# A change to a kernel

A Trainium2 kernel in raw Bass. Each change is traced through the code before it is run; then its result is given, and at the end why.

## The inputs

From the reference program:

~~~python
D_MODEL = 1024
BATCH = 1
SEQ = 512
DEPTH = 2
DEC_BATCH = 1
DEC_SEQ = 32
PAST_LEN = 256
CHUNK = 64
NORM_EPS = 1e-6
A_HEADS = 4
A_DK = 128
A_DV = 128
A_W = A_HEADS * A_DV
A_COLS = 4 * A_W + 2 * A_HEADS
FORGET_BIAS_LO = 3.0
FORGET_BIAS_HI = 6.0
B_HEADS = 8
B_KV = 2
B_GROUP = B_HEADS // B_KV
B_HD = 64
B_W = B_HEADS * B_HD
B_COLS = B_W + 2 * B_KV * B_HD
WINDOW = 128
WIN_CHUNKS = WINDOW // CHUNK
NUM_BUCKETS = 32
REL_MAX_DIST = 256
C_HEADS = 8
C_HD = 64
C_W = C_HEADS * C_HD
C_DECAY_LORA = 64
C_AAA_LORA = 64
C_GATE_LORA = 128
C_COLS = 3 * C_W + C_DECAY_LORA + C_AAA_LORA + C_GATE_LORA
GN_EPS = 64e-5
N_BRANCH = 3
IN_COLS = A_COLS + B_COLS + C_COLS + N_BRANCH * D_MODEL
D_FF = -(-8 * D_MODEL // (3 * 256)) * 256
kernel_name = 'hybrid_streaming_encoder_step'
~~~

The reference program's inputs, by name, type and shape:

~~~text
x_prompt: float32 [1, 512, 1024]
x_sample: float32 [1, 32, 1024]
cache_swa_k: float32 [2, 1, 128, 2, 64]
cache_swa_v: float32 [2, 1, 128, 2, 64]
state_mlstm_c: float32 [2, 1, 4, 128, 128]
state_mlstm_n: float32 [2, 1, 4, 128]
state_mlstm_m: float32 [2, 1, 4]
state_rwkv_s: float32 [2, 1, 8, 64, 64]
state_rwkv_shift: float32 [2, 1, 1, 1792]
w_in: float32 [2, 1024, 7688]
norm_mix_pre: float32 [2, 1024]
norm_mix_post: float32 [2, 1024]
norm_ffn_pre: float32 [2, 1024]
norm_ffn_post: float32 [2, 1024]
a_gate_bias: float32 [2, 8]
a_norm: float32 [2, 512]
rel_bias: float32 [32, 8]
b_sinks: float32 [2, 8]
c_mu: float32 [2, 1792]
c_w0: float32 [2, 512]
c_w_w2: float32 [2, 64, 512]
c_a0: float32 [2, 512]
c_w_a2: float32 [2, 64, 512]
c_w_g2: float32 [2, 128, 512]
c_k_k: float32 [2, 512]
c_k_a: float32 [2, 512]
c_r_k: float32 [2, 512]
c_gn_g: float32 [2, 512]
c_gn_b: float32 [2, 512]
w_branch_a: float32 [2, 512, 1024]
w_branch_b: float32 [2, 512, 1024]
w_branch_c: float32 [2, 512, 1024]
w_out: float32 [2, 1024, 1024]
w_ffn_in: float32 [2, 1024, 5632]
w_ffn_out: float32 [2, 2816, 1024]
~~~

## The kernel

This version passes the check below. Parts that the changes do not touch are left out, as marked.

~~~python
import math
from contextlib import ExitStack
import numpy as np
import concourse.bass as bass
from concourse import mybir
P = 128
D = 1024
TP, TS = 512, 32
T = TP + TS
DEPTH = 2
KD = D // P
A_H, A_W = 4, 512
# ... lines 13 to 17 left out
CT = C_COLS // P
# ... lines 19 to 25 left out
NORM_EPS, GN_EPS = 1e-6, 64e-5
# ... lines 27 to 32 stand in the diff
GROUPS = 5
PARAM_ROWS = [("norm_mix_pre", KD), ("norm_mix_post", KD), ("norm_ffn_pre", KD), ("norm_ffn_post", KD),
              ("c_mu", CT), ("state_rwkv_shift", CT), ("a_norm", 4), ("c_w0", 4), ("c_a0", 4), ("c_k_k", 4),
              ("c_k_a", 4), ("c_r_k", 4), ("c_gn_g", 4), ("c_gn_b", 4)]
PARAM_AT, _n = {}, 0
for _name, _rows in PARAM_ROWS:
    PARAM_AT[_name] = _n
    _n += _rows
NPARAM = _n
# ... lines 42 to 91 left out
    at, cols, parts = {}, 0, []
    for k, x in c.items():
        at[k] = (cols, x.shape[1])
        cols += x.shape[1]
        parts.append(x)
    return at, np.concatenate(parts, axis=1).astype(np.float32)
class Count:
    def __init__(self, sem):
        self.sem, self.value, self.seen = sem, 0, {}
    def inc(self, ins, n=1):
        ins.then_inc(self.sem, n)
        self.value += n
    def wait_next(self, eng, who, n=1):
        self.seen[who] = self.seen.get(who, 0) + n
        eng.wait_ge(self.sem, self.seen[who])
# ... lines 107 to 113 left out
class Bank:
# ... lines 115 to 117 left out
        self.empty = {r: Count(sem(f"{name}_emptied_by_{r}")) for r in ("act", "dve")}
        self.last = None
        self.marks = {}
    def claim(self, pe):
        if self.last:
            pe.wait_ge(self.empty[self.last].sem, self.full[self.last].value)
    def filled(self, ins, reader, mark=None):
        self.full[reader].inc(ins)
        self.last = reader
        self.marks[mark] = (self.empty[reader].sem, self.full[reader].value)
    def read(self, eng, reader):
        self.full[reader].wait_next(eng, reader)
    def wait_emptied(self, eng, mark):
        eng.wait_ge(*self.marks[mark])
def weave(items, fillers):
    out, used = [], 0
    for i, item in enumerate(items):
        out.append(item)
        upto = (i + 1) * len(fillers) // len(items)
        out += fillers[used:upto]
        used = upto
    return out
def gate_order():
    return [(b, m) for m in range(KD) for b in range(2)] + [(2, m) for m in range(KD)]
GATES = gate_order()
def make_plan():
    plan = [("load_x",)]
    for l in range(DEPTH):
# ... lines 146 to 156 left out
        for g in range(GROUPS):
# ... lines 158 to 170 stand in the diff
        plan += [("norm_pre", l, 2)]
# ... lines 172 to 177 left out
GEMMS = {"cols_c": "act", "cols_a": "act", "cols_b": "act", "gate": "act", "branch": "dve", "mix": "act",
         "ffn_gate": "dve", "ffn_up": "dve", "ffn_out": "act"}
UNSPLIT = {"branch"}
def view(ap, free, start=0):
    return bass.AP(tensor=ap.tensor, offset=ap.offset + start, ap=[list(ap.ap[0])] + [list(x) for x in free])
def build(nc, a, o):
    F32, F32R = mybir.dt.float32, mybir.dt.float32r
    ALU, ACT, AX = mybir.AluOpType, mybir.ActivationFunctionType, mybir.AxisListType
    plan = make_plan()
# ... lines 187 to 194 left out
        at = base[0]
# ... lines 196 to 198 left out
    def place(name, shape, at, dt=F32):
        n = 4 * int(np.prod(shape[1:]))
        assert at + n <= limit, (name, at + n, limit)
        return nc.alloc_sbuf_tensor_at(name, shape, dt, offset=at)
# ... lines 203 to 205 left out
    prm = fixed("params", [P, DEPTH, NPARAM])
# ... lines 207 to 209 left out
    lora = fixed("lora", [P, 1024])
# ... lines 211 to 214 left out
    stats = fixed("stats", [P, 64])
    s_nat = fixed("c_state_natural", [P, 4, 64])
    s_out = fixed("c_state_out", [P, 4, 64])
# ... lines 218 to 220 left out
    xnh_at = region(2 * 4 * KD * T)
    xh = place("xn_high", [P, KD, T], xnh_at, F32R)
    xl = place("xn_low", [P, KD, T], xnh_at + 4 * KD * T, F32R)
    wraw = fixed("w_raw", [P, NRAW, 8, P])
    wh = fixed("w_high", [P, NSPLIT, 8, P], F32R)
    wl = fixed("w_low", [P, NSPLIT, 8, P], F32R)
    arena = base[0]
    cc_at = arena
    craw_at = (cc_at + 4 * CT * CW + 63) // 64 * 64
    a_work = (craw_at + 4 * 2 * (CW + 1) + 63) // 64 * 64
    acols_at = (limit - 4 * 16 * T) // 64 * 64
    cc = place("c_cols", [P, CT, CW], cc_at)
# ... lines 233 to 235 left out
    def worker(start):
        at = [start]
        def w(name, shape, dt=F32):
            t = place(name, shape, at[0], dt)
            at[0] += (4 * int(np.prod(shape[1:])) + 31) // 32 * 32
            return t
        w.end = lambda: at[0]
        return w
# ... lines 244 to 250 left out
    w = worker(craw_at)
    decay_log, in_rate, kk, scratch, kprime, cum = (w(n, [P, 512]) for n in (
# ... lines 253 to 260 stand in the diff
    rhs_z = w("c_rhs_z", [P, 8, 64])
# ... lines 262 to 267 stand in the diff
    pt0 = w("b_probsT_first", [P, 512])
# ... lines 269 to 273 left out
    assert w.end() <= acols_at + 4 * AQ * T
    w = worker(rest)
# ... lines 276 to 281 stand in the diff
    r_lf, r_f = a_den[:, 0, :], a_den[:, 1, :]
# ... lines 283 to 291 left out
    squares = place("squares", [P, KD, T], acols_at)
    mixed = place("mixed", [P, KD, T], acols_at + 4 * KD * T)
    rstd = place("rstd", [P, T], a_work)
    w = worker(arena)
    hid_h = w("hidden_high", [P, KF, T], F32R)
    hid_l = w("hidden_low", [P, KF, T], F32R)
# ... lines 298 to 304 stand in the diff
    bias_line = w("bias_line", [8, 256])
    table = w("bias_table", [32, 8])
    y_tok = place("y_tokens", [P, 5, D], arena)
    ctx = ExitStack()
    with ctx:
        gp = ctx.enter_context(nc.psum_tensor("psum_products", [P, 4, 512], F32))
        mp = [ctx.enter_context(nc.psum_tensor(f"psum_mixer{i}", [P, 512], F32)) for i in range(4)]
# ... lines 312 to 317 left out
        def C(name, lo=0, n=None):
            at, width = const_at[name]
            return cst[:, at + lo:at + (width if n is None else lo + n)]
        bank = [Bank(f"bank{i}", mp[i], sem) for i in range(4)]
        landed = [count(f"weights_landed{i}") for i in range(NRAW)]
        high_ready, low_ready = count("w_high_ready"), count("w_low_ready")
        products = count("products_done")
        emptied = {r: count(f"products_emptied_by_{r}") for r in ("act", "dve")}
        xn_part, xh_ready, xl_ready = count("xn_ready"), count("xn_high_ready"), count("xn_low_ready")
        sq_ready = count("squares_ready")
        chains = {e: count(f"{e}_steps") for e in ("act", "dve", "pe", "pool")}
        ld_const, ld_x, ld_prm, ld_layer = (count(n) for n in ("consts_in", "x_in", "params_in", "layer_in"))
# ... lines 330 to 332 left out
        def flow(name):
            if name not in flows:
                flows[name] = count(name)
            return flows[name]
        units = [s for s in plan if s[0] in GEMMS]
        unit_no = {s: i for i, s in enumerate(units)}
        split_no, unsplit_no, n_split, n_unsplit = {}, {}, 0, 0
# ... lines 340 to 356 left out
        def unit_parts(s):
            kind, l = s[0], s[1]
            def cols(src, c0, n=P, m0=0, rows=None):
                v = src[l] if rows is None else src[l, rows[0]:rows[1]]
                nk = v.shape[0] // P
                return ((slice(0, P), slice(0, nk), slice(m0, m0 + n)),
                        v[:, c0:c0 + n].rearrange("(k p) m -> p k m", p=P))
            if kind == "cols_c":
                return [cols(a["w_in"], OFF_C + s[2] * P)]
            if kind == "cols_a":
                if s[2] < 16:
                    return [cols(a["w_in"], s[2] * P)]
                return [cols(a["w_in"], 4 * A_W, A_H, 0), cols(a["w_in"], 4 * A_W + A_H, A_H, 32)]
            if kind == "cols_b":
                if s[2] < 4:
                    return [cols(a["w_in"], OFF_B + s[2] * 64, 64, 0), cols(a["w_in"], OFF_B + 256 + s[2] * 64, 64, 64)]
                return [cols(a["w_in"], OFF_B + s[2] * P)]
            if kind == "gate":
                return [cols(a["w_in"], OFF_G + s[2] * D + s[3] * P)]
            if kind == "branch":
                c0 = s[3] * P
                if s[2] == 1:
                    v = a["w_branch_b"][l].rearrange("(v m d) n -> v d m n", v=2, d=64)
                    return [((slice(64 * i, 64 * i + 64), slice(0, 4), slice(0, P)), v[i, :, :, c0:c0 + P])
                            for i in range(2)]
                return [cols(a["w_branch_a" if s[2] == 0 else "w_branch_c"], c0)]
            if kind == "mix":
                return [cols(a["w_out"], s[2] * P)]
            if kind == "ffn_gate":
                return [cols(a["w_ffn_in"], s[2] * P)]
            if kind == "ffn_up":
                return [cols(a["w_ffn_in"], D_FF + s[2] * P)]
            k0 = 8 * s[3]
            return [cols(a["w_ffn_out"], s[2] * P, rows=(k0 * P, min(k0 + 8, KF) * P))]
# ... lines 391 to 397 left out
        def pair_view(pair, lo=0, hi=P):
            return gp[lo:hi, 2 * pair:2 * pair + 2, 0:HALF]
        def halves(ap):
            return ap.rearrange("p (b n) -> p b n", b=2)
        def c_group(g):
            return (P, P * g, 2, 64) if g < 4 else (TS, TP + 1, 1, TS)
        def gv(t, n):
            return t[:, 0:4 * n].rearrange("p (f n) -> p f n", n=n)
# ... lines 406 to 410 left out
        def _(pe):
            def mm(out, lhsT, rhs, start=True, stop=True):
                return pe.matmul(out, lhsT, rhs, start=start, stop=stop, skip_group_check=True)
# ... lines 414 to 417 left out
            def gemm(s, rh=None, rl=None, rhs=None, first=True, last=True, cut=HALF, wait_k=False, k0=0, nk=8, spare=False,
# ... lines 419 to 425 left out
                if s in split_no:
                    slot = split_no[s] % NSPLIT
                    if ks[0] == 0:
                        pe.wait_ge(low_ready.sem, split_no[s] + 1)
                else:
                    at, value = landed_at[s]
                    slot = unit_no[s] % NRAW
                    if ks[0] == 0:
                        pe.wait_ge(landed[at].sem, value)
                if first and ks[0] == 0 and tile_no[key] >= 2:
                    _, r, t = tiles[order[tile_no[key] - 2]]
                    pe.wait_ge(emptied[r].sem, t)
# ... lines 438 to 466 left out
            def fill(steps):
                if unit_at[0] < len(units):
                    s = units[unit_at[0]]
# ... lines 470 to 493 stand in the diff
                    b.claim(pe)
# ... lines 495 to 498 left out
                for k in range(KD):
# ... lines 500 to 505 stand in the diff
                bank[0].filled(pe.transpose(mp[0][0:2 * CT, 0:P], shift_out[:], C("ident")), "act")
            def c_prep(l, g):
                n, at, nch, L = c_group(g)
# ... lines 509 to 537 left out
            def heads():
                for p in range(4):
                    for q in range(2):
                        yield 2 * p + q, p, q
# ... lines 542 to 601 left out
            def c_chain(l, g, c):
# ... lines 603 to 617 left out
                flow("c_state").wait_next(pe, "pe")
# ... lines 619 to 645 left out
                for h, p, q in heads():
                    out = mp[3][64 * q:64 * q + 64, p * L:(p + 1) * L]
                    mm(out, vt[r, h * 64:(h + 1) * 64], b_rk[r, h, 1, 0:L], start=False, stop=False)
# ... lines 649 to 677 stand in the diff
                    flow("a_rows").wait_next(pe, "pe")
# ... lines 679 to 815 left out
            for s in plan:
                kind = s[0]
# ... lines 818 to 824 stand in the diff
                elif kind in ("cols_c", "cols_a", "cols_b", "gate", "ffn_gate", "ffn_up", "branch"):
                    if kind == "branch" and s[3] == 0:
                        if s[2] == 0:
                            flow("a_h").wait_next(pe, "pe")
# ... lines 829 to 845 stand in the diff
                    pe.wait_ge(flow("x_new").sem, KD * 2 * DEPTH)
# ... lines 847 to 852 stand in the diff
                if kind in GEMMS:
                    unit_at[0] += 1
        @block.scalar
        def _(act):
            step = Lane(act, chains["act"])
            def fn(out, in_, f, **kw_):
                return act.activation(out, in_, f, **kw_)
            def split_high(n):
                if n >= n_split:
                    return
                s = split_units[n]
                if n >= NSPLIT:
                    act.wait_ge(products.sem, unit_no[split_units[n - NSPLIT]] + 1)
                at, value = landed_at[s]
                act.wait_ge(landed[at].sem, value)
                nk = nk_of(s)
                high_ready.inc(fn(wh[:, n % NSPLIT, 0:nk], wraw[:, unit_no[s] % NRAW, 0:nk], ACT.Copy))
            def product_done(s):
# ... lines 871 to 892 stand in the diff
                            bias=C("scalars", 0, 1)), bank[b].empty["act"])
                step(fn(rstd[:], rstd[:], ACT.Exp, scale=-0.5), flow("rstd"))
# ... lines 895 to 922 left out
            def c_prep(l, g):
                n, at, nch, L = c_group(g)
                if g == 0:
# ... lines 926 to 932 stand in the diff
                        ins = fn(gv(dst, n)[:, f, :], mp[b][:, f * n:(f + 1) * n], ACT.Tanh, scale=0.5,
                                 bias=half_w0a0[:, l, 4 * b + f:4 * b + f + 1])
# ... lines 935 to 968 left out
            def c_chain(l, g, c):
                n, at, nch, L = c_group(g)
# ... lines 971 to 993 stand in the diff
                if j < 16:
                    step(fn(halves(acols[:, (j + AQ) % 16, :]), pair_view(pair), ACT.Copy), emptied["act"])
# ... lines 996 to 999 left out
            def cols_b(s):
# ... lines 1001 to 1074 left out
            def gate(s):
                l, b, m = s[1:]
# ... lines 1077 to 1096 stand in the diff
                    norm_pre(*s[1:])
                elif kind == "norm_post":
# ... lines 1099 to 1105 left out
                elif kind == "gate":
                    gate(s)
# ... lines 1108 to 1113 stand in the diff
                        act.wait_ge(flow("hidden").sem, KF * s[1] + s[2] - 1)
                    step(fn(halves(ffn_t[:, s[2] % 2, :]), pair_view(pair), ACT.Tanh, scale=0.5), flow("ffn_tanh"))
                elif kind == "ffn_up":
                    act.wait_ge(emptied["dve"].sem, tiles[s][2])
                    step(fn(hid_h[:, s[2], :], ffn_p[:, s[2] % 2, :], ACT.Copy), flow("hidden_high"))
                elif kind == "ffn_out":
# ... lines 1120 to 1137 stand in the diff
            step = Lane(dve, chains["dve"])
            tt, stt, ts = dve.tensor_tensor, dve.scalar_tensor_tensor, dve.tensor_scalar
            MUL, ADD, SUB, MAX, MIN = ALU.mult, ALU.add, ALU.subtract, ALU.max, ALU.min
            def product_done(s):
# ... lines 1142 to 1156 stand in the diff
                if w_ == 0:
# ... lines 1158 to 1191 left out
            def c_prep(l, g):
                n, at, nch, L = c_group(g)
                r4 = cc[:, 0:4, at:at + n]
                k4 = cc[:, 4:8, at:at + n]
                v4 = cc[:, 8:12, at:at + n]
                f4 = lambda t: t[:, 0:4 * n]
                if g == 0:
                    dve.wait_ge(flow("a_state_stored").sem, 96 * (l + 1))
# ... lines 1200 to 1207 stand in the diff
                step(dve.tensor_tensor_scan(f4(cum), mask[:, 0:4 * n], f4(decay_log), 0.0, MUL, ADD))
                step(tt(f4(decay_log), f4(cum), f4(decay_log), SUB), flow("c_cum"))
# ... lines 1210 to 1263 left out
            def c_chain(l, g, c):
# ... lines 1265 to 1270 left out
                    step(dve.tensor_copy(stats[0:1, 61:62], stats[0:1, 61:62]), flow("c_state"))
                r = slice(64 * c, 64 * c + L)
                cur = (2 * g + c) % 2
# ... lines 1274 to 1277 left out
                bank[2].read(dve, "dve")
# ... lines 1279 to 1298 stand in the diff
                step(dve.tensor_copy(r_lf[q, :], r_nm[32:36, :]))
# ... lines 1300 to 1398 left out
            def branch(s):
# ... lines 1400 to 1402 left out
                    dve.wait_ge(flow("b_stored").sem, 96 * (l + 1))
# ... lines 1404 to 1411 stand in the diff
                flow("hidden_high").wait_next(dve, "dve")
                step(tt(hid_l[:, j, :], ffn_p[:, j % 2, :], hid_h[:, j, :].bitcast(F32), SUB), flow("hidden"))
            for s in plan:
# ... lines 1415 to 1445 left out
                elif kind == "store_y":
                    for t in range(5):
                        n, at = group(t)
# ... lines 1449 to 1458 stand in the diff
        @block.sync
        def _(sp):
            with nc.allow_non_contiguous_dma(reason="small vectors"):
# ... lines 1462 to 1476 stand in the diff
                h0 = bias_dram
                for hh in range(2):
                    for t in range(4):
                        head = 4 * (t // 2) + 2 * (t % 2) + hh
                        src = bass.AP(tensor=h0.tensor, offset=h0.offset + head * 64 * 256 + 63, ap=[[255, 64], [1, KEYS]])
                        put(bias_in, bias_p[64 * hh:64 * hh + 64, t, :], src)
                for kv in range(2):
                    for m in range(4):
# ... lines 1485 to 1504 stand in the diff
                    kind, l = s[0], s[1] if len(s) > 1 else 0
                    if kind in GEMMS and unit_no[s] + NRAW - 1 < len(units):
                        load_unit(units[unit_no[s] + NRAW - 1])
                    if kind == "norm_pre" and s[2] == 0:
                        sp.wait_ge(sq_ready.sem, KD * (4 * l + 1))
                        put(flow("x_kept"), x_dram, x[:].rearrange("p k t -> p (k t)"))
                        if l > 0:
                            sp.wait_ge(products.sem, unit_no[("mix", l - 1, 0)] + 1)
# ... lines 1513 to 1527 left out
                    if kind == "c_shift_out":
                        flow("shift_rows").wait_next(sp, "sp")
# ... lines 1530 to 1536 stand in the diff
                    if kind == "mix" and s[2] == 0:
                        sp.wait_ge(products.sem, unit_no[s] + 1)
                        sp.wait_ge(flow("x_kept").sem, 16 * (l + 1))
                        put(flow("x_back"), x[:].rearrange("p k t -> p (k t)"), x_dram)
                    if kind == "a_chunk_out" and s[2] in (3, 4):
                        pre = "p" if s[2] == 3 else "s"
                        bank[2].wait_emptied(sp, ("a_state", l, s[2]))
# ... lines 1544 to 1547 left out
                        if s[2] == 3:
                            sp.wait_ge(done.sem, done.value)
                            put(flow("a_state_in"), cn[:, :, 0:P], a["state_mlstm_c"][l, 0].rearrange("h k v -> k h v"))
                            put(flow("a_state_in"), ncol[:], a["state_mlstm_n"][l, 0].rearrange("h k -> k h"))
                    if kind == "a_finish":
                        flow("a_h").wait_next(sp, "sp")
                        sp.wait_ge(flow("x_kept").sem, 16 * (l + 1))
                        put(flow("b_cache_in"), kcache[:], a["cache_swa_k"][l, 0].rearrange("t v d -> t (v d)"))
                        put(flow("b_cache_in"), vcache[:], a["cache_swa_v"][l, 0].rearrange("t v d -> t (v d)"))
                    if kind == "b_values":
                        bank[2].wait_emptied(sp, ("b_values", l))
# ... lines 1559 to 1563 left out
                        sp.wait_ge(flow("b_cache_in").sem, 32 * (l + 1))
# ... lines 1565 to 1568 left out
                for t in range(5):
                    bank[2 * (t % 2)].wait_emptied(sp, ("y", t, 0))
                    bank[2 * (t % 2) + 1].wait_emptied(sp, ("y", t, 1))
# ... lines 1572 to 1575 left out
                for c in (stored, flow("shift_stored"), flow("c_state_stored"), flow("a_state_stored"), flow("b_stored")):
                    sp.wait_ge(c.sem, c.value)
# ... lines 1578 to 1611 left out
~~~

## The check

Each version is built for the chip and then run in the instruction-level simulator with its race detector on. The run must end, and the outputs must be finite and agree with the reference within bounds. A version can fail by a data race, a semaphore race, a deadlock, NaN or inf, wrong values, a read of memory that it has not written, or a refusal by the build. The simulator fills memory that was never written with NaN and refuses most reads of bytes that still belong to an earlier tile.

## Change 1, to the kernel above

~~~diff
--- before.py
+++ after.py
@@ -27,6 +27,7 @@
 HALF = T // 2
 SPLIT_C = 256
 CW = TP + 1 + TS
+Y_CUT = 273
 KEYS = WINDOW + CHUNK
 KEYS_S = WINDOW + TS
 NRAW, NSPLIT = 3, 2
@@ -158,13 +159,15 @@
             c += [("c_prep", l, g), ("c_gram", l, g)]
             c += [("c_level", l, g, k) for k in range(1, 6 if g < 4 else 5)]
             c += [("c_chain", l, g, k) for k in range(2 if g < 4 else 1)]
-            c += [("c_finish", l, g)]
+            c += [("c_state_out", l, g)] if g >= 3 else []
         products = []
         for b, m in GATES[:2 * KD]:
             products += [("gate", l, b, m), ("branch", l, b, m)]
         plan += weave(c, products)
-        for b, m in GATES[2 * KD:]:
-            plan += [("gate", l, b, m), ("branch", l, b, m)]
+        finish = [("c_gate_in", l)] + [("c_variance", l, f) for f in range(4)]
+        finish += [("c_rsqrt", l)] + [("c_finish", l, f) for f in range(4)]
+        plan += weave(finish, [("gate", l, 2, m) for m in range(KD)])
+        plan += [("branch", l, 2, m) for m in range(KD)]
         plan += [("merge_split", l)]
         plan += [("mix", l, m) for m in range(KD)]
         plan += [("norm_post", l, 1)]
@@ -253,8 +256,8 @@
         "c_decay_log", "c_in_rate", "c_kk", "c_scratch", "c_kprime", "c_cum"))
     kap_r = w("c_kappa_r", [P, 4, 2, P])
     tanh_w = w("c_tanh_w", [64, P])
-    sig_g = w("c_sig_g", [P, P])
     vt, kt, bt = (w(n, [P, 512]) for n in ("c_v_tokens", "c_k_tokens", "c_b_tokens"))
+    a_rb_at = w.end()
     a_rb = w("c_a_rb", [P, 8, 2, 64])
     b_rk = w("c_b_rk", [P, 8, 2, 64])
     inv, invT, w_lev, neg_z = (t[:].rearrange("p (h t) -> p h t", t=64) for t in (scratch, kk, in_rate, kprime))
@@ -262,6 +265,7 @@
     state = w("c_state", [P, 2, 4, 64])
     diag = w("c_block_diagonal", [P, 3, 8, P])
     a_bd, w_bd, invT_bd = diag[:, 0], diag[:, 1], diag[:, 2]
+    bh_at = w.end()
     bh = w("b_heads", [P, 4, T])
     rest = (w.end() + 63) // 64 * 64
     w = worker(rest)
@@ -276,6 +280,13 @@
     gate_t = w("gate_tanh", [P, 2, T])
     prod = w("gate_product", [P, 2, T])
     assert w.end() <= acols_at + 4 * AQ * T
+    w = worker(craw_at)
+    y_dev = w("c_y_deviation", [P, 4, CW])
+    y_rn = w("c_y_rsqrt", [P, 4, CW])
+    y_sq = w("c_y_squares", [P, 2, CW])
+    assert w.end() <= a_rb_at
+    gate_c = place("gate_tanh_c", [P, KD, T], a_rb_at)
+    assert a_rb_at + 4 * KD * T <= bh_at
     w = worker(a_work)
     r_li, r_m, r_g, r_in, r_nm, r_wk = (w(n, [P, T]) for n in ("a_li", "a_m", "a_g", "a_inter", "a_negm", "a_wk"))
     a_den = w("a_den", [P, 4, T])
@@ -298,7 +309,7 @@
     ffn_t = w("ffn_tanh", [P, 2, T])
     ffn_p = w("ffn_product", [P, 2, T])
     ffn_y = place("ffn_y", [P, KD, T], xnh_at)
-    sq2 = place("squares_ffn", [P, KD, T], arena)
+    sq2 = place("squares_ffn", [P, KD, T], xnh_at + 4 * KD * T)
     w = worker(arena)
     x_tok = w("x_tokens", [P, 5, D])
     prm_rows = w("param_rows", [P, DEPTH, P])
@@ -470,24 +481,23 @@
                     if s[0] in ("cols_c", "gate") or (s[0] == "branch" and s[3] > 0):
                         product(s, steps)
             def sum_squares(src):
-                bank[0].claim(pe)
-                bank[1].claim(pe)
-                for k in range(KD):
-                    sq_ready.wait_next(pe, "pe")
-                    for b in range(2):
-                        last = mm(mp[b][:, 0:HALF], C("ones"), src[:, k, b * HALF:(b + 1) * HALF],
-                                  start=(k == 0), stop=(k == KD - 1))
-                        if k == KD - 1:
-                            bank[b].filled(last, "act")
+                for k in range(sums_done[0], KD):
+                    sum_step(src, k)
+                sums_done[0] = 0
+            sums_done = [0]
+            def sum_step(src, k):
+                if k == 0:
+                    bank[0].claim(pe)
+                    bank[1].claim(pe)
+                sq_ready.wait_next(pe, "pe")
+                for b in range(2):
+                    last = mm(mp[b][:, 0:HALF], C("ones"), src[:, k, b * HALF:(b + 1) * HALF],
+                              start=(k == 0), stop=(k == KD - 1))
+                    if k == KD - 1:
+                        bank[b].filled(last, "act")
+                sums_done[0] = k + 1
             def load_x():
-                pe.wait_ge(ld_const.sem, 32)
-                pe.wait_ge(ld_prm.sem, 16 * DEPTH * len(PARAM_ROWS))
-                bank[0].claim(pe)
-                for l in range(DEPTH):
-                    last = pe.transpose(mp[0][:, l * P:l * P + NPARAM], prm_rows[0:NPARAM, l, :], C("ident")[0:NPARAM, 0:NPARAM])
-                bank[0].filled(last, "act")
-                bank[1].claim(pe)
-                bank[1].filled(mm(mp[1][0:8, 0:256], table[:], C("bucket_hot")[0:32]), "dve")
+                pe.wait_ge(ld_const.sem, 16)
                 pe.wait_ge(ld_x.sem, 16 * 5)
                 for k in range(KD):
                     b = bank[2 + k % 2]
@@ -500,6 +510,13 @@
                     last = pe.transpose(mp[0][:, k * TS:(k + 1) * TS], x_tok[0:TS, 4, k * P:(k + 1) * P],
                                         C("ident")[0:TS, 0:TS])
                 bank[0].filled(last, "act")
+                pe.wait_ge(ld_prm.sem, 16 * (1 + DEPTH * len(PARAM_ROWS)))
+                bank[0].claim(pe)
+                for l in range(DEPTH):
+                    last = pe.transpose(mp[0][:, l * P:l * P + NPARAM], prm_rows[0:NPARAM, l, :], C("ident")[0:NPARAM, 0:NPARAM])
+                bank[0].filled(last, "act")
+                bank[1].claim(pe)
+                bank[1].filled(mm(mp[1][0:8, 0:256], table[:], C("bucket_hot")[0:32]), "dve")
             def c_shift_out():
                 flow("shift_cols").wait_next(pe, "pe")
                 bank[0].claim(pe)
@@ -649,29 +666,31 @@
                     last = mm(out, neg_z[r, h, :], a_rb[r, h, 1, 0:L], start=False)
                 bank[3].filled(last, "act", ("c_y", l, g, c))
                 fill(4)
-            def c_finish(l, g):
-                n, at, nch, L = c_group(g)
-                y = cc[:, 0:4, at:at + n]
-                bank[0].claim(pe)
-                bank[3].wait_emptied(pe, ("c_y", l, g, nch - 1))
-                bank[0].filled(mm(mp[0][:, 0:4 * n], C("headones"), y), "dve")
-                bank[1].claim(pe)
-                flow("c_gate_in").wait_next(pe, "pe")
-                for f in range(4):
-                    last = mm(mp[1][:, f * n:(f + 1) * n], lora[:, 512 + f * P:512 + (f + 1) * P], sig_g[:, 0:n])
-                bank[1].filled(last, "act")
+            def c_state_out(l, g):
+                flow("c_state").wait_next(pe, "pe")
+                cur = 0 if g == 3 else 1
+                bank[3].claim(pe)
+                for h, p, q in heads():
+                    last = mm(mp[3][64 * q:64 * q + 64, p * 64:(p + 1) * 64], state[64 * q:64 * q + 64, cur, p, :],
+                              C("ident")[64 * q:64 * q + 64, 64 * q:64 * q + 64])
+                bank[3].filled(last, "act", ("c_state", l, g))
+            def over_sequence(first, weights, src, reader, mark=None):
+                for b in range(2):
+                    bank[first + b].claim(pe)
+                    c0, c1 = (0, Y_CUT) if b == 0 else (Y_CUT, CW)
+                    bank[first + b].filled(mm(mp[first + b][:, 0:c1 - c0], weights, src[:, c0:c1]), reader, mark)
+            def c_variance(l, f):
+                if f == 0:
+                    bank[3].wait_emptied(pe, ("c_state", l, 4))
+                over_sequence(0, C("headones"), cc[:, f, :], "dve")
                 fill(3)
-                bank[2].claim(pe)
                 flow("c_dev_sq").wait_next(pe, "pe")
-                bank[2].filled(mm(mp[2][:, 0:4 * n], C("headones"), scratch[:, 0:4 * n]), "act")
-                if g >= 3:
-                    flow("c_state").wait_next(pe, "pe")
-                    cur = 0 if g == 3 else 1
-                    bank[3].claim(pe)
-                    for h, p, q in heads():
-                        last = mm(mp[3][64 * q:64 * q + 64, p * 64:(p + 1) * 64], state[64 * q:64 * q + 64, cur, p, :],
-                                  C("ident")[64 * q:64 * q + 64, 64 * q:64 * q + 64])
-                    bank[3].filled(last, "act", ("c_state", l, g))
+                over_sequence(2, C("headones"), y_sq[:, f % 2, :], "act", ("c_var", l, f))
+            def c_finish(l, f):
+                if f == 0:
+                    flow("c_gate_in").wait_next(pe, "pe")
+                over_sequence(2 * (f % 2), lora[:, 512 + f * P:512 + (f + 1) * P], cc[:, 13, :], "dve")
+                fill(2)
             def a_chunk(l, g):
                 n, at = group(g)
                 if g == 0:
@@ -818,7 +837,7 @@
                 if kind == "load_x":
                     load_x()
                 elif kind == "norm_pre":
-                    sum_squares(squares if s[2] == 0 or s[2] == 2 else sq2)
+                    sum_squares(squares)
                     first_user["norm"] = True
                 elif kind == "norm_post":
                     sum_squares(squares if s[2] == 1 else sq2)
@@ -829,17 +848,21 @@
                         elif s[2] == 1:
                             bank[0].wait_emptied(pe, ("b_out", s[1], 8))
                         else:
-                            flow("c_h").wait_next(pe, "pe", GROUPS)
+                            flow("c_h").wait_next(pe, "pe")
                     product(s)
                 elif kind == "merge_split":
                     pass
                 elif kind == "mix":
                     gemm(s, rh=xh, rl=xl, wait_k=s[2] == 0)
+                    if s[2]:
+                        sum_step(squares, s[2] - 1)
                 elif kind == "ffn_out":
                     l, m, q = s[1:]
                     if m == 0 and q == 0:
                         flow("hidden").wait_next(pe, "pe", KF)
                     gemm(s, rh=hid_h, rl=hid_l, k0=8 * q, nk=nk_of(s), first=q == 0, last=q == 2)
+                    if q == 0 and m:
+                        sum_step(sq2, m - 1)
                 elif kind == "c_shift_out":
                     c_shift_out()
                 elif kind == "store_y":
@@ -847,6 +870,8 @@
                     store_y()
                 else:
                     {"c_prep": c_prep, "c_gram": c_gram, "c_level": c_level, "c_chain": c_chain, "c_finish": c_finish,
+                     "c_state_out": c_state_out, "c_gate_in": lambda l: None, "c_rsqrt": lambda l: None,
+                     "c_variance": c_variance,
                      "a_rows": lambda l: None, "a_rows_exp": lambda l: None, "a_chunk": a_chunk,
                      "a_chunk_out": a_chunk_out, "a_finish": a_finish, "b_values": b_values,
                      "b_chunk": b_chunk}[kind](*s[1:])
@@ -871,22 +896,25 @@
                 act.wait_ge(products.sem, unit_no[s] + 1)
                 return tiles[s[:3] if s[0] == "ffn_out" else s][0]
             def load_x():
-                act.wait_ge(ld_const.sem, 32)
-                bank[0].read(act, "act")
-                step(fn(prm[:, :, :], mp[0][:, 0:DEPTH * P].rearrange("p (l n) -> p l n", n=P)[:, :, 0:NPARAM], ACT.Copy),
-                     bank[0].empty["act"])
                 for k in range(1, KD, 2):
                     bank[3].read(act, "act")
                     step(fn(x[:, k, 0:TP], mp[3][:], ACT.Copy), bank[3].empty["act"])
                 bank[0].read(act, "act")
                 step(fn(x[:, :, TP:T], mp[0][:, 0:KD * TS].rearrange("p (k n) -> p k n", n=TS), ACT.Copy), bank[0].empty["act"])
+                bank[0].read(act, "act")
+                step(fn(prm[:, :, :], mp[0][:, 0:DEPTH * P].rearrange("p (l n) -> p l n", n=P)[:, :, 0:NPARAM], ACT.Copy),
+                     bank[0].empty["act"])
+                act.wait_ge(ld_const.sem, 16)
                 flow("x_even").wait_next(act, "act", 4)
+            l_first = [0]
             def norm(src, sq, which):
-                for k in range(KD):
-                    if which in ("x", "x_new"):
-                        if which == "x_new":
-                            flow("x_new").wait_next(act, "act")
+                for k in range(KD if src is x else 0):
+                    if which == "x_new":
+                        flow("x_new").wait_next(act, "act")
                     sq_ready.inc(fn(sq[:, k, :], src[:, k, :], ACT.Square))
+                    if l_first[0] == 0:
+                        split_high(0)
+                    l_first[0] += 1
                 for b in range(2):
                     bank[b].read(act, "act")
                     step(fn(rstd[:, b * HALF:(b + 1) * HALF], mp[b][:, 0:HALF], ACT.Ln, scale=1.0 / D,
@@ -926,7 +954,6 @@
                     act.wait_ge(flow("c_col").sem, CT * (l + 1))
                     act.wait_ge(flow("a_state_stored").sem, 96 * (l + 1))
                 step(fn(tanh_w[:, 0:n], cc[0:64, 12, at:at + n], ACT.Tanh), flow("c_tanh_w"))
-                step(fn(sig_g[:, 0:n], cc[:, 13, at:at + n], ACT.Tanh, scale=0.5), flow("c_sig_raw"))
                 for b, dst, name in ((0, decay_log, "c_lw"), (1, in_rate, "c_la")):
                     bank[b].read(act, "act")
                     for f in range(4):
@@ -971,23 +998,27 @@
                 bank[3].read(act, "act")
                 step(fn(cc[:, 0:4, at + c * L:at + c * L + L], mp[3][:, 0:4 * L].rearrange("p (f t) -> p f t", t=L),
                         ACT.Copy), bank[3].empty["act"])
-            def c_finish(l, g):
-                n, at, nch, L = c_group(g)
+            def c_state_out(l, g):
+                bank[3].read(act, "act")
+                before = 2 * l + g - 3
+                if before:
+                    act.wait_ge(flow("c_state_stored").sem, 16 * before)
+                step(fn(s_out[:, :, :], mp[3][:, 0:256].rearrange("p (f t) -> p f t", t=64), ACT.Copy),
+                     bank[3].empty["act"])
+            def c_gate_in(l):
+                step(fn(cc[:, 13, :], cc[:, 13, :], ACT.Tanh, scale=0.5), flow("c_gate_tanh"))
+            def c_variance(l, f):
                 flow("c_dev").wait_next(act, "act")
-                step(fn(scratch[:, 0:4 * n], kk[:, 0:4 * n], ACT.Square), flow("c_dev_sq"))
-                bank[1].read(act, "act")
-                step(fn(cum[:, 0:4 * n], mp[1][:, 0:4 * n], ACT.Copy), bank[1].empty["act"])
-                bank[2].read(act, "act")
-                step(fn(kprime[:, 0:4 * n], mp[2][:, 0:4 * n], ACT.Ln, scale=1.0 / 64, bias=C("scalars", 1, 1)),
-                     bank[2].empty["act"])
-                step(fn(kprime[:, 0:4 * n], kprime[:, 0:4 * n], ACT.Exp, scale=-0.5), flow("c_gn_r"))
-                if g >= 3:
-                    bank[3].read(act, "act")
-                    before = 2 * l + g - 3
-                    if before:
-                        act.wait_ge(flow("c_state_stored").sem, 16 * before)
-                    step(fn(s_out[:, :, :], mp[3][:, 0:256].rearrange("p (f t) -> p f t", t=64), ACT.Copy),
-                         bank[3].empty["act"])
+                if f >= 2:
+                    bank[3].wait_emptied(act, ("c_var", l, f - 2))
+                step(fn(y_sq[:, f % 2, :], y_dev[:, f, :], ACT.Square), flow("c_dev_sq"))
+                for b in range(2):
+                    bank[2 + b].read(act, "act")
+                    c0, c1 = (0, Y_CUT) if b == 0 else (Y_CUT, CW)
+                    step(fn(y_rn[:, f, c0:c1], mp[2 + b][:, 0:c1 - c0], ACT.Ln, scale=1.0 / 64, bias=C("scalars", 1, 1)),
+                         bank[2 + b].empty["act"])
+            def c_rsqrt(l):
+                step(fn(y_rn[:], y_rn[:], ACT.Exp, scale=-0.5), flow("c_gn_r"))
             def cols_a(s):
                 l, j = s[1:]
                 pair = product_done(s)
@@ -1077,20 +1108,20 @@
                 i = GATES.index((b, m))
                 if i == 0:
                     act.wait_ge(flow("b_stored").sem, 96 * (l + 1))
-                if i >= 2:
+                if 2 <= i < 2 * KD:
                     act.wait_ge(emptied["dve"].sem, tiles[("branch", l) + GATES[i - 2]][2])
                 pair = product_done(s)
-                step(fn(halves(gate_t[:, i % 2, :]), pair_view(pair), ACT.Tanh, scale=0.5), emptied["act"])
+                dst = gate_c[:, m, :] if b == 2 else gate_t[:, i % 2, :]
+                step(fn(halves(dst), pair_view(pair), ACT.Tanh, scale=0.5), emptied["act"])
             def merge_split(l):
                 for k in range(KD):
                     flow("merged").wait_next(act, "act")
                     xh_ready.inc(fn(xh[:, k, :], merged[:, k, :], ACT.Copy, scale=0.5))
             split_units = [s for s in units if s in split_no]
-            split_high(0)
             for s in plan:
                 kind = s[0]
-                if s in split_no:
-                    split_high(split_no[s] + 1)
+                if kind in GEMMS and unit_no[s] + 1 < len(units) and units[unit_no[s] + 1] in split_no:
+                    split_high(split_no[units[unit_no[s] + 1]])
                 if kind == "load_x":
                     load_x()
                 elif kind == "norm_pre":
@@ -1108,6 +1139,7 @@
                 elif kind == "mix":
                     pair = product_done(s)
                     step(fn(halves(mixed[:, s[2], :]), pair_view(pair), ACT.Copy), emptied["act"])
+                    sq_ready.inc(fn(squares[:, s[2], :], mixed[:, s[2], :], ACT.Square))
                 elif kind == "ffn_gate":
                     pair = product_done(s)
                     if s[2] >= 2:
@@ -1120,18 +1152,20 @@
                     if s[3] == 2:
                         pair = product_done(s)
                         step(fn(halves(ffn_y[:, s[2], :]), pair_view(pair), ACT.Copy), emptied["act"])
+                        sq_ready.inc(fn(sq2[:, s[2], :], ffn_y[:, s[2], :], ACT.Square))
                 elif kind == "store_y":
                     for t in range(5):
                         n, at = group(t)
                         b = bank[2 * (t % 2) + 1]
                         b.read(act, "act")
                         step(fn(y_tok[0:n, t, 512:1024], b.t[0:n, :], ACT.Copy), b.empty["act"])
-                elif kind == "branch":
+                elif kind == "branch" or kind == "c_finish":
                     pass
                 else:
                     {"c_shift_out": c_shift_out, "c_prep": c_prep, "c_gram": c_gram, "a_rows_exp": a_rows_exp,
+                     "c_state_out": c_state_out, "c_gate_in": c_gate_in, "c_variance": c_variance, "c_rsqrt": c_rsqrt,
                      "a_chunk_out": a_chunk_out, "c_level": c_level, "c_chain": c_chain,
-                     "c_finish": c_finish, "a_rows": a_rows, "a_chunk": a_chunk, "a_finish": a_finish,
+                     "a_rows": a_rows, "a_chunk": a_chunk, "a_finish": a_finish,
                      "b_values": b_values, "b_chunk": b_chunk, "merge_split": merge_split}[kind](*s[1:])
         @block.vector
         def _(dve):
@@ -1142,15 +1176,15 @@
                 dve.wait_ge(products.sem, unit_no[s] + 1)
                 return tiles[s][0]
             def load_x():
-                dve.wait_ge(ld_const.sem, 32)
-                bank[1].read(dve, "dve")
-                step(dve.tensor_copy(bias_line[:], mp[1][0:8, 0:256]), bank[1].empty["dve"])
-                step(dve.tensor_copy(stats[0:1, 61:62], bias_line[0:1, 0:1]), flow("bias_line"))
+                step(dve.memset(stats[:], 0.0))
                 for k in range(0, KD, 2):
                     bank[2].read(dve, "dve")
                     step(dve.tensor_copy(x[:, k, 0:TP], mp[2][:]), bank[2].empty["dve"])
                     step(dve.tensor_copy(stats[0:1, 61:62], stats[0:1, 61:62]), flow("x_even"))
-                step(dve.memset(stats[:], 0.0))
+                dve.wait_ge(ld_const.sem, 16)
+                bank[1].read(dve, "dve")
+                step(dve.tensor_copy(bias_line[:], mp[1][0:8, 0:256]), bank[1].empty["dve"])
+                step(dve.tensor_copy(stats[0:1, 61:62], bias_line[0:1, 0:1]), flow("bias_line"))
             def norm_pre(l, w_):
                 g0 = PARAM_AT["norm_mix_pre" if w_ == 0 else "norm_ffn_pre"]
                 flow("rstd").wait_next(dve, "dve")
@@ -1200,8 +1234,6 @@
                     step(dve.memset(diag[:], 0.0))
                 step(tt(gv(kk, n), k4, view(prm[:, l, PARAM_AT["c_k_k"]:], [[1, 4], [0, n]]), MUL),
                      flow("c_kk_raw"))
-                flow("c_sig_raw").wait_next(dve, "dve")
-                step(ts(sig_g[:, 0:n], sig_g[:, 0:n], 0.5, 0.5, MUL, ADD), flow("c_gate_in"))
                 bank[0].wait_emptied(dve, ("c_lw", l, g))
                 step(ts(f4(decay_log), f4(decay_log), C1, C1, MUL, ADD))
                 mask = C("scan64") if L == 64 else C("scan32")
@@ -1279,20 +1311,30 @@
                 nxt = state[:, 1 - cur]
                 step(tt(nxt, state[:, cur], mp[2][:, 0:256].rearrange("p (f i) -> p f i", i=64), ADD), bank[2].empty["dve"])
                 step(tt(nxt, nxt, view(cum[:], [[n, 4], [0, 64]], c * L + L - 1), MUL), flow("c_state"))
-            def c_finish(l, g):
-                n, at, nch, L = c_group(g)
-                f4 = lambda t: t[:, 0:4 * n]
-                y4, v4 = cc[:, 0:4, at:at + n], cc[:, 8:12, at:at + n]
-                par = lambda name: view(prm[:, l, PARAM_AT[name]:], [[1, 4], [0, n]])
-                bank[0].read(dve, "dve")
-                step(stt(out=gv(kk, n), in0=gv(mp[0], n), scalar=-1.0 / 64, in1=y4, op0=MUL, op1=ADD), bank[0].empty["dve"])
+            def c_gate_in(l):
+                flow("c_gate_tanh").wait_next(dve, "dve")
+                step(ts(cc[:, 13, :], cc[:, 13, :], 0.5, 0.5, MUL, ADD), flow("c_gate_in"))
+            def c_variance(l, f):
+                for b in range(2):
+                    bank[b].read(dve, "dve")
+                    c0, c1 = (0, Y_CUT) if b == 0 else (Y_CUT, CW)
+                    step(stt(out=y_dev[:, f, c0:c1], in0=mp[b][:, 0:c1 - c0], scalar=-1.0 / 64, in1=cc[:, f, c0:c1],
+                             op0=MUL, op1=ADD), bank[b].empty["dve"])
                 step(dve.tensor_copy(stats[0:1, 61:62], stats[0:1, 61:62]), flow("c_dev"))
-                flow("c_gn_r").wait_next(dve, "dve")
-                step(tt(f4(kk), f4(kk), f4(kprime), MUL))
-                step(tt(gv(kk, n), gv(kk, n), par("c_gn_g"), MUL))
-                step(tt(gv(kk, n), gv(kk, n), par("c_gn_b"), ADD))
-                step(tt(gv(kk, n), gv(kk, n), v4, ADD))
-                step(tt(y4, gv(kk, n), gv(cum, n), MUL), flow("c_h"))
+            def c_finish(l, f):
+                if f == 0:
+                    flow("c_gn_r").wait_next(dve, "dve")
+                d = y_dev[:, f, :]
+                gain, offset = (prm[:, l, PARAM_AT[name] + f:PARAM_AT[name] + f + 1] for name in ("c_gn_g", "c_gn_b"))
+                step(stt(out=d, in0=d, scalar=gain, in1=y_rn[:, f, :], op0=MUL, op1=MUL))
+                step(stt(out=d, in0=d, scalar=offset, in1=cc[:, 8 + f, :], op0=ADD, op1=ADD))
+                for b in range(2):
+                    bk = 2 * (f % 2) + b
+                    bank[bk].read(dve, "dve")
+                    c0, c1 = (0, Y_CUT) if b == 0 else (Y_CUT, CW)
+                    step(tt(cc[:, f, c0:c1], y_dev[:, f, c0:c1], mp[bk][:, 0:c1 - c0], MUL), bank[bk].empty["dve"])
+                if f == 3:
+                    step(dve.tensor_copy(stats[0:1, 61:62], stats[0:1, 61:62]), flow("c_h"))
             def a_rows(l):
                 dve.wait_ge(emptied["act"].sem, tiles[("cols_a", l, 16)][2])
                 q = slice(0, 4)
@@ -1404,8 +1446,8 @@
                 pair = product_done(s)
                 dve.wait_ge(emptied["act"].sem, tiles[("gate", l, b, m)][2])
                 dst = merged[:, m, :] if b == 0 else prod[:, i % 2, :]
-                step(stt(out=halves(dst), in0=halves(gate_t[:, i % 2, :]), scalar=1.0, in1=pair_view(pair), op0=ADD, op1=MUL),
-                     emptied["dve"])
+                gate_ = gate_c[:, m, :] if b == 2 else gate_t[:, i % 2, :]
+                step(stt(out=halves(dst), in0=halves(gate_), scalar=1.0, in1=pair_view(pair), op0=ADD, op1=MUL), emptied["dve"])
                 if b:
                     step(tt(merged[:, m, :], merged[:, m, :], dst, ADD), flow("merged") if b == 2 else None)
             def hidden_low(j):
@@ -1449,10 +1491,12 @@
                         b = bank[2 * (t % 2)]
                         b.read(dve, "dve")
                         step(dve.tensor_copy(y_tok[0:n, t, 0:512], b.t[0:n, :]), b.empty["dve"])
-                elif kind in ("cols_a", "cols_b", "gate", "mix", "ffn_out", "c_shift_out", "a_rows_exp"):
+                elif kind in ("cols_a", "cols_b", "gate", "mix", "ffn_out", "c_shift_out", "a_rows_exp", "c_state_out",
+                              "c_rsqrt"):
                     pass
                 else:
                     {"c_prep": c_prep, "c_gram": c_gram, "c_level": c_level, "c_chain": c_chain, "c_finish": c_finish,
+                     "c_gate_in": c_gate_in, "c_variance": c_variance,
                      "a_chunk_out": a_chunk_out,
                      "a_rows": a_rows, "a_chunk": a_chunk, "a_finish": a_finish, "b_values": b_values,
                      "b_chunk": b_chunk}[kind](*s[1:])
@@ -1462,15 +1506,29 @@
                 def put(c, dst, src):
                     c.inc(sp.dma_start(dst, src), 16)
                 put(ld_const, cst[:], consts_dram)
-                put(ld_const, table[:], a["rel_bias"])
+                for t in range(4):
+                    put(ld_x, x_tok[:, t, :], a["x_prompt"][0, t * P:(t + 1) * P, :])
+                put(ld_x, x_tok[0:TS, 4, :], a["x_sample"][0])
+                put(ld_prm, table[:], a["rel_bias"])
                 for l in range(DEPTH):
                     for name, rows in PARAM_ROWS:
                         src = a[name][l] if name != "state_rwkv_shift" else a[name][l, 0, 0]
                         at = PARAM_AT[name]
                         put(ld_prm, prm_rows[at:at + rows, l, :], src.rearrange("(r c) -> r c", c=P))
-                for t in range(4):
-                    put(ld_x, x_tok[:, t, :], a["x_prompt"][0, t * P:(t + 1) * P, :])
-                put(ld_x, x_tok[0:TS, 4, :], a["x_sample"][0])
+                def free_raw(u):
+                    s = units[u]
+                    if s in split_no:
+                        sp.wait_ge(low_ready.sem, split_no[s] + 1)
+                    else:
+                        sp.wait_ge(products.sem, unit_no[s] + 1)
+                def load_unit(s):
+                    u = unit_no[s]
+                    if u >= NRAW:
+                        free_raw(u - NRAW)
+                    for (ps, ks_, ms), src in unit_parts(s):
+                        put(landed[u % NRAW], wraw[ps, u % NRAW, ks_, ms], src)
+                for s in units[0:NRAW - 1]:
+                    load_unit(s)
                 flow("bias_line").wait_next(sp, "sp")
                 put(bias_out, bias_dram.rearrange("h (q n) -> h q n", n=256), view(bias_line[:], [[0, 64], [1, 256]]))
                 bias_out.wait_next(sp, "sp", 16)
@@ -1485,20 +1543,6 @@
                         src = bass.AP(tensor=h0.tensor, offset=h0.offset + (4 * kv + m) * 64 * 256 + 63,
                                       ap=[[255, TS], [1, KEYS_S]])
                         put(bias_in, bias_s[TS * m:TS * m + TS, kv, :], src)
-                def free_raw(u):
-                    s = units[u]
-                    if s in split_no:
-                        sp.wait_ge(low_ready.sem, split_no[s] + 1)
-                    else:
-                        sp.wait_ge(products.sem, unit_no[s] + 1)
-                def load_unit(s):
-                    u = unit_no[s]
-                    if u >= NRAW:
-                        free_raw(u - NRAW)
-                    for (ps, ks_, ms), src in unit_parts(s):
-                        put(landed[u % NRAW], wraw[ps, u % NRAW, ks_, ms], src)
-                for s in units[0:NRAW - 1]:
-                    load_unit(s)
                 def vec(ap):
                     return ap.rearrange("(n u) -> n u", u=1)
                 for s in plan:
@@ -1530,7 +1574,7 @@
                         for i, name in enumerate(("p_rwkv_shift", "s_rwkv_shift")):
                             put(flow("shift_stored"), o[name][l, 0, 0].rearrange("(r c) -> r c", c=P),
                                 shift_rows[CT * i:CT * i + CT, :])
-                    if kind == "c_finish" and s[2] >= 3:
+                    if kind == "c_state_out":
                         bank[3].wait_emptied(sp, ("c_state", l, s[2]))
                         put(flow("c_state_stored"),
                             o["p_rwkv_s" if s[2] == 3 else "s_rwkv_s"][l, 0].rearrange("(p q) i j -> (q i) p j", q=2), s_out[:])
~~~

### Trace

1. The hunks, in order.
- Constants: `Y_CUT = 273`.
- Plan: `c_finish` per group goes. `c_state_out` is added at g 3 and 4. Then come `c_gate_in`, 4 `c_variance`, `c_rsqrt` and 4 `c_finish`, woven with 8 gates, then 8 branches.
- SBUF: `sig_g` goes; `y_dev`, `y_rn`, `y_sq` at `craw_at`; `gate_c` at `a_rb_at`; `sq2` moves onto `xl`.
- PE: `sum_step`, reordered `load_x`, new c functions over banks 0-3, `sum_step` inside `mix` and `ffn_out`, `c_h` waited once.
- ACT: `load_x` order, squares moved into `mix`/`ffn_out`, `split_high` timing, c functions, `gate_c`.
- DVE: `stats` memset first, `c_sig_raw` wait removed, c functions, `branch` reads `gate_c`.
- SP: x loads before parameters, `table` counted on `ld_prm`, first two `load_unit` calls before the bias DMAs, `c_state_out` store.

2. Space of the overlays. `craw_at` holds six 2048-byte tiles (12288), `kap_r` 4096, `tanh_w` 512 and three 2048-byte tiles, so `a_rb_at` is 23040 bytes on. `y_dev` and `y_rn` take 8720 each, padded to 8736; `y_sq` takes 4360, padded to 4384. The sum is 21856, under 23040. `gate_c` takes 4*8*544 = 17408. Behind `a_rb_at` stand 4096, 4096, 2048 (`rhs_z`), 2048 (`state`) and 12288 (`diag`), 24576 before `bh_at`. Both asserts hold.

3. Can `gate_c` overwrite `state` or `diag` while they are read? The weave has 10 items and 8 gates, cumulative 0,1,2,3,4,4,5,6,7,8, so gate (2,0) follows `c_variance(l,0)`. ACT writes it after its own `c_state_out`, whose `bank[3].read` follows the PE reads of `state`. The Trainium skill says matmuls complete in program order, so earlier PE reads of `a_rb` and `diag` are over. The last DVE write of `state` increments `c_state`, which PE awaited. This closes.

4. Can `y_dev`, `y_rn` or `y_sq` meet old readers? DVE writes `y_dev` after `bank[0].read`, filled after PE's `bank[3].wait_emptied(pe, ("c_state", l, 4))`. ACT's own reads precede that emptying. `y_rn` covers `cum`, last read by DVE in the state update that increments `c_state`; PE and then ACT are behind it. `y_sq` lies on the token tiles, read only before `c_state_out` by printed users.

5. Removed per-group waits: does the next group's `c_prep` start too soon? The last chain matmul reads `neg_z`, which is `kprime`, and `a_rb`. DVE's early write in the next group is only `kk`; its later writes follow `bank[0].wait_emptied(dve, ("c_lw", l, g))`. That emptying follows a PE matmul issued after the chain. `kk` is `invT`; the printed tail does not read it, and the state product DVE has read from bank 2 follows the solve that would. ACT writes `decay_log` and `in_rate` after `bank[3].read` of the chain output. The removed `c_sig_raw` wait is covered by that `c_lw` wait.

6. Column 512 of `cc` is now read: group 4 starts at `TP + 1` = 513, but the new code spans 0..544. Who writes it? The raw tile is `CW + 1` = 546 wide: shift, 512, shift, 32. A difference over neighbours gives exactly 545 columns, column 512 included. The writing lines are left out, so this is not proved. Each new operation is columnwise, so a finite value there harms no other column.

7. Banks in the new c phase. `c_variance` f fills 0 and 1 for DVE (273 and 272 columns, each inside 512), DVE empties both and raises `c_dev`; ACT squares, raises `c_dev_sq`; PE fills 2 and 3 for ACT. At f=2 ACT waits mark `("c_var", l, 0)`, already emptied by itself, and that emptying follows PE's read of `y_sq` slot 0. `c_finish` uses banks 0,1 at f=0, 2,3 at f=1 and repeats; `claim` uses the last reader, so DVE or ACT has emptied each. `c_gn_r`, `c_gate_in` and `c_h` are each raised and awaited once a layer. The arithmetic is (y-mean)*gain*rsqrt, plus offset and v, times gate, as before.

8. Sums in `mix`: ACT at unit m raises `sq_ready`; PE after gemm m runs `sum_step(squares, m-1)`. First trip m=1 gives k=0 and claims banks 0,1; m=7 gives k=6; `norm_post` does k=7 and resets. `ffn_out` does the same at q=0, when m-1 has been copied. Thus 8 increments per norm and 32 a layer, matching SP's `KD * (4 * l + 1)`. `norm` skips squares unless `src is x`; the calling lines are left out. `squares` at mix 0 follows a product with `wait_k`, so `merged` has been consumed. `sq2` on `xl` follows an `ffn_out` product, after all readers of `xl`; it no longer lies on the hidden tiles.

9. `split_high`: unit 0 is split in the first norm. Each later split unit is split at its predecessor's step; at a branch the next gate is split. It waits for the split unit two back, which is already earlier in PE order. SP loads unit u+2 at step u and frees slot u-1, so the weights for u+1 were issued at u-1. With eight branches in a row `free_raw` waits the product of branch m-1, which PE reaches. `fill` sees branch (2,m) only after plan steps reach it. No cycle appears.

10. Startup. Constants alone count 16 on `ld_const`; `ld_x` reaches 80; `ld_prm` counts `1 + DEPTH * len(PARAM_ROWS)` transfers. Bank 0 goes x tail then parameters, and ACT reads it in that order. Bank 1 is read by DVE after `ld_const`. DVE memsets `stats` before its copies; the old order had the memset last, but column 61 is rewritten with a finite bias value.

11. The first weights now land without waiting for `bias_out`. Could `c_cols` overwrite `bias_line` during its DMA? `bias_line` is at arena bytes 21504..22528. A `cc` tile is 2180 bytes, so tiles 9 and 10 overlap. Only units 0 and 1 are loaded before `bias_out.wait_next(sp, "sp", 16)`; later units land after the DMA. `craw` starts at 30528, clear of it. The order of `cols_c` units is in left-out plan lines.

12. `gate_c` against `branch`: DVE waits `emptied["act"]` for the matching gate, so the read is ordered. `c_state_out` stores after the `("c_state", l, g)` mark, and ACT waits `16 * before` before rewriting `s_out`. New operands are ACT and DVE reads of PSUM with fp32 SBUF outputs, legal for both.

13. No certain fault is found. The riskiest new access is `gate_c` over `state` and `diag`, closed by `bank[3].read(act, "act")` in `c_state_out`. What remains is the writer of column 512, the callers of `norm`, the order of the first units and the users of `prm` in left-out lines. The forecast is a pass.

Verdict before the run: it passes the check (chance of passing: 77 in 100).

### Result

The version passed the check.

## Why change 1 passed

A near version deadlocked:

~~~text
DeadlockException: Deadlock detected!
simulate(): machine quiescent with 54 timeline(s) still parked — deadlock:
  core 0 I-20746: parked on SemWait { wait: SyncWait { sync_type: semaphore, id: 117, ant_name: Some("weights_landed1"), wait_mode: sem_ge_imm, wait_value: Some(528), wait_reg: None }, receive_overhead_ns: 8 }
  core 0 I-24623: parked on SemWait { wait: SyncWait { sync_type: semaphore, id: 121, ant_name: Some("products_done"), wait_mode: sem_ge_imm, wait_value: Some(79), wait_reg: None }, receive_overhead_ns: 11 }
[cut]
~~~

From that version to this one:

~~~diff
--- before.py
+++ after.py
@@ -1121,6 +1121,6 @@
             for s in plan:
                 kind = s[0]
-                if s in split_no:
-                    split_high(split_no[s] + 1)
+                if kind in GEMMS and unit_no[s] + 1 < len(units) and units[unit_no[s] + 1] in split_no:
+                    split_high(split_no[units[unit_no[s] + 1]])
                 if kind == "load_x":
                     load_x()
~~~

The place most likely to break was the early weight split on ACT, with the plan now putting eight branches before the first mix. The near version ran `split_high(split_no[s] + 1)` at a split unit, before that unit's own copy. Counting 14, 17 and 6 column units and 32 woven gate and branch units, gate (2,7) is unit 76, the branches are 77 to 84 and mix 0 is 85.

At gate (2,7) ACT therefore waited for unit 85's weights. 85 mod 3 is 1, and 29 units up to it use that slot. The parked `weights_landed1` value, 528, is 33 parts at 16, so 4 of those units would have a second part: branches (1,0), (1,3) and (1,6), which are units 40, 52 and 64, and one column unit, whose place is in left-out plan lines. ACT never emptied gate (2,7)'s tile, so PE could not start unit 78, which needs the tile two back. `products_done` 79 is unit 78's completion, so SP, and DVE too, likely stalled there. The message names no engines.

This version splits mix 0 at unit 84, under `units[unit_no[s] + 1] in split_no`. Gate (2,7) is emptied by then, and SP loads unit 85 at step 83 after unit 82's product, which PE reaches. The rule is from the code: a wait must not stand ahead of work that its own condition needs.

On a chip. No chip run of this version is shown, and a pass in the simulator leaves that open.

The trace in hindsight. The forecast was right. Step 9 decided it: splitting "at its predecessor's step" is the very line that the near version lacked, and the eight-branch run it weighed is where that version stopped. The step did not work the counts 76, 78 and 85, nor note that the split precedes the unit's own copy. Steps 5, 6, 8 and 11 rested partly on left-out lines; the pass settles in the simulator their doubts about column 512, the callers of `norm`, the first units' order and the remaining chain readers.

To carry over. When a plan change puts a run of units that skip a stage before one that needs it, recount how far ahead each prefetching wait reaches against the buffer slots, and check that it does not precede the engine's own release of a tile that its own condition needs.
